# A change to a kernel

A Trainium2 kernel in raw Bass. Each change is traced through the code before it is run; then its result is given, and at the end why.

## The inputs

From the reference program:

~~~python
D_MODEL = 1024
BATCH = 1
SEQ = 256
DEPTH = 1
DEC_BATCH = 8
DEC_SEQ = 16
PAST_LEN = 128
CHUNK = 64
D_RNN = D_MODEL
N_LRU_BLOCKS = 16
LRU_BLOCK = D_RNN // N_LRU_BLOCKS
CONV_WIDTH = 4
LRU_C = 8.0
MLP_CHUNK = 128
N_MLP_GROUPS = 4
MLP_GROUP_DIM = D_MODEL // 8
D_MLP = N_MLP_GROUPS * MLP_GROUP_DIM
SPLITS = (D_RNN, 2 * D_RNN, 2 * D_RNN + D_MLP, 2 * D_RNN + 2 * D_MLP, 2 * D_RNN + 2 * D_MLP + D_MODEL)
N_IN = 2 * D_RNN + 2 * D_MLP + 2 * D_MODEL
N_EXPERTS = 32
TOP_K = 4
D_EXPERT = D_MODEL
SWIGLU_LIMIT = 7.0
SWIGLU_ALPHA = 1.702
MOE_BLOCK = 128
RMS_EPS = 1e-6
LN_EPS = 1e-5
kernel_name = "hawk_gmlp_moe_streaming_step"
_drawn_inputs = setup_inputs
def setup_inputs(seed: int = 0) -> dict:
    key = jax.random.key(seed)
    ks = iter(jax.random.split(key, 40))
    def nrm(shape, scale):
        return jax.random.normal(next(ks), shape, jnp.float32) * scale
    u_a = jax.random.uniform(next(ks), (DEPTH, D_RNN), jnp.float32, minval=0.9, maxval=0.999)
    return {
        "x_prompt": nrm((BATCH, SEQ, D_MODEL), 1.0),
        "x_sample": nrm((DEC_BATCH, DEC_SEQ, D_MODEL), 1.0),
        "state_conv": nrm((DEPTH, DEC_BATCH, CONV_WIDTH - 1, D_RNN), 1.0),
        "state_h": nrm((DEPTH, DEC_BATCH, D_RNN), 0.5),
        "norm1_g": 1.0 + nrm((DEPTH, D_MODEL), 0.02),
        "w_in": nrm((DEPTH, D_MODEL, N_IN), D_MODEL ** -0.5),
        "conv_w": nrm((DEPTH, CONV_WIDTH, D_RNN), CONV_WIDTH ** -0.5),
        "conv_b": nrm((DEPTH, D_RNN), 0.01),
        "w_rg": nrm((DEPTH, N_LRU_BLOCKS, LRU_BLOCK, LRU_BLOCK), LRU_BLOCK ** -0.5),
        "b_rg": nrm((DEPTH, D_RNN), 0.01),
        "w_ig": nrm((DEPTH, N_LRU_BLOCKS, LRU_BLOCK, LRU_BLOCK), LRU_BLOCK ** -0.5),
        "b_ig": nrm((DEPTH, D_RNN), 0.01),
        "lru_lambda": jnp.log(u_a) - jnp.log1p(-u_a),
        "ln_v_g": 1.0 + nrm((DEPTH, D_MLP), 0.02),
        "ln_v_b": nrm((DEPTH, D_MLP), 0.01),
        "w_s": nrm((DEPTH, N_MLP_GROUPS, MLP_CHUNK, MLP_CHUNK), MLP_CHUNK ** -0.5),
        "b_s": 1.0 + nrm((DEPTH, N_MLP_GROUPS, MLP_CHUNK), 0.1),
        "w_proj_a": nrm((DEPTH, D_RNN, D_MODEL), D_RNN ** -0.5),
        "w_proj_b": nrm((DEPTH, D_MLP, D_MODEL), D_MLP ** -0.5),
        "w_out": nrm((DEPTH, D_MODEL, D_MODEL), D_MODEL ** -0.5),
        "norm2_g": 1.0 + nrm((DEPTH, D_MODEL), 0.02),
        "w_router": nrm((DEPTH, D_MODEL, N_EXPERTS), D_MODEL ** -0.5),
        "b_router": nrm((DEPTH, N_EXPERTS), 0.01),
        "w_gate_up": nrm((DEPTH, N_EXPERTS, D_MODEL, 2 * D_EXPERT), D_MODEL ** -0.5),
        "b_gate_up": nrm((DEPTH, N_EXPERTS, 2 * D_EXPERT), 0.01),
        "w_down": nrm((DEPTH, N_EXPERTS, D_EXPERT, D_MODEL), D_EXPERT ** -0.5),
        "b_down": nrm((DEPTH, N_EXPERTS, D_MODEL), 0.01),
        "final_norm_g": 1.0 + nrm((D_MODEL,), 0.02),
    }
def setup_inputs(seed=0):
    import zlib
    import numpy as np
    out = dict(_drawn_inputs(seed))
    spreads = {}
    factors = {'b_rg': 23.801,
     'b_ig': 15.854,
     'ln_v_g': 2.831,
     'ln_v_b': 4.607,
     'b_gate_up': 8.0,
     'b_down': 8.0,
     'final_norm_g': 9.685}
    for name, (base, spread) in spreads.items():
        noise = np.random.default_rng([zlib.crc32(name.encode()), seed]).standard_normal(out[name].shape)
        drawn = base * np.exp(spread * noise) if base else spread * noise
        out[name] = __import__('jax').numpy.asarray(drawn.astype(out[name].dtype))
    for name, factor in factors.items():
        out[name] = (out[name] * factor).astype(out[name].dtype)
    return out
~~~

## The kernel

This version passes the check below. Parts that the changes do not touch are left out, as marked.

~~~python
from contextlib import ExitStack
import concourse.bass as bass
from concourse import mybir
ALU = mybir.AluOpType
ACT = mybir.ActivationFunctionType
F32 = mybir.dt.float32
F32R = mybir.dt.float32r
BF16 = mybir.dt.bfloat16
I32 = mybir.dt.int32
U32 = mybir.dt.uint32
AX_X = mybir.AxisListType.X
P = 128
D = 1024
CB = D // P
# ... lines 15 to 17 left out
TT = T // P
# ... lines 19 to 23 left out
NE = 32
TOPK = 4
LIMIT, ALPHA = 7.0, 1.702
RMS_EPS, LN_EPS = 1e-6, 1e-5
KB = 4
UC = 512
# ... lines 30 to 36 stand in the diff
Z_U = 2
PB_U = Z_U + 2 * NZ
PA_U = PB_U + 2
# ... lines 40 to 50 stand in the diff
OVER_STEP = 2 * SLOTS
OVER_SLOTS = tuple((LOADS[LAST] + m_) % RINGS for m_ in range(EXP_U))
OVER_ROWS = 5
OVER_GROUP = 8
OVER_GROUPS = -(-(T * TOPK // (SLOTS + 1)) // OVER_GROUP)
OVER_N = OVER_GROUP * OVER_GROUPS + 1
COMBINE_BANKS = (4, 6, 4)
def strips(shape):
    w = NE if shape is WIDE else SLOTS
    owner = [x for width, x in shape for _ in range(width // w)]
    return [(w * i, w, x) for i, x in enumerate(owner)]
# ... lines 62 to 72 left out
):
    base = (nc.sbuf_base + 31) // 32 * 32
    with ExitStack() as ctx:
        def at(name, offset, shape, dt=F32):
# ... lines 77 to 86 stand in the diff
        lru_a = at("lru_a", 81920, [P, CB // 2, T])
        wst = at("wst", 88064, [P, 2, MG, P])
# ... lines 89 to 95 left out
        xt = at("xt", 102400, [P, CB, P])
        g1 = at("g1", 106496, [P, 2, UC])
        u1 = at("u1", 110592, [P, 2, UC])
# ... lines 99 to 104 left out
        act_t = at("act_t", 176128, [P, CB, P])
        gate_a = at("gate_a", 151552, [P, CB, T])
        xs = at("xs", 151552, [P, TT, D])
        scale = at("scale", 139264, [P, TT, P])
        bias_hl = at("bias_hl", 114688, [2 * NE, 2 * D], F32R)
# ... lines 110 to 113 left out
        state_in = at("state_in", 172032, [32, D])
        pos_q = at("pos_q", 180224, [P, TT, NE])
        pos_o = at("pos_o", 180608, [P, TT, 1 + 3 * NE])
        iota_t = at("iota_t", 172032, [P, T])
# ... lines 118 to 123 stand in the diff
        gate_now = at("gate_now", 175968, [P, 1])
        pick = at("pick", 186880, [P, TT, P])
        over_eq = at("over_eq", 184320, [1, OVER_ROWS, 3 * NE])
        larger = at("larger", 106496, [P, NE, NE])
        ranked = at("ranked", 110592, [1, NE, NE])
# ... lines 129 to 137 left out
        fnb = at("fnb", 205824, [P, D])
        rows = at("rows", 209920, [ROWS, P])
        ident = at("ident", 210432, [P, P])
# ... lines 141 to 143 left out
        small = at("small", 211488, [P, 320])
# ... lines 145 to 151 left out
        ones_b = at("ones_b", 101504, [P, P], BF16)
        onehot = at("onehot", 101760, [P, NE])
        zero_b = at("zero_b", 98944, [P, UC], BF16)
# ... lines 155 to 174 left out
        groups = at("groups", 189184, [1, OVER_GROUPS])
        group_n = at("group_n", 189216, [1, 1])
# ... lines 177 to 195 stand in the diff
        squared, rstd_in, rstd_out, scale_ready = sem("squared"), sem("rstd_in"), sem("rstd_out"), sem("scale_ready")
        state_turned, state_copied, low_first = sem("state_turned"), sem("state_copied"), sem("low_first")
        rows_turned, rows_copied, xs_turned, xn_high, xn_ready = (
            sem("rows_turned"), sem("rows_copied"), sem("xs_turned"), sem("xn_high"), sem("xn_ready"))
        lam_in, lam_exp, lam_ln_in, lam_ln, lam_ready = (
            sem("lam_in"), sem("lam_exp"), sem("lam_ln_in"), sem("lam_ln"), sem("lam_ready"))
        z_ready, z_evac, conv_done = sem("z_ready"), sem("z_evac"), sem("conv_done")
        gates_mm, gates_read, decay_ready, mult_in, mult_ready, lru_ready, scanned = (
            sem("gates_mm"), sem("gates_read"), sem("decay_ready"), sem("mult_in"), sem("mult_ready"),
            sem("lru_ready"), sem("scanned"))
        vmix_read = sem("vmix_read")
        v_mm, v_read, ln_in, ln_out, v_ready = sem("v_mm"), sem("v_read"), sem("ln_in"), sem("ln_out"), sem("v_ready")
        ws_turned, ws_ready, vmix_mm, yb_ready = sem("ws_turned"), sem("ws_ready"), sem("vmix_mm"), sem("yb_ready")
        pb_mm, pb_read, pa_mm, mrg_ready, wo_mm, y_ready = (
            sem("pb_mm"), sem("pb_read"), sem("pa_mm"), sem("mrg_ready"), sem("wo_mm"), sem("y_ready"))
        st_packed, st_turned, st_ready = sem("st_packed"), sem("st_turned"), sem("st_ready")
        sq2, r2_in, r2_out, xn2_ready, y_turned, yt_ready, wr_loaded, wr_ready = (
            sem("sq2"), sem("r2_in"), sem("r2_out"), sem("xn2_ready"), sem("y_turned"), sem("yt_ready"),
            sem("wr_loaded"), sem("wr_ready"))
        logits_mm, top_ready, top_exp, mask_ready, pos_mm, post_mm, gat3_ready, gtab_ready = (
            sem("logits_mm"), sem("top_ready"), sem("top_exp"), sem("mask_ready"), sem("pos_mm"),
            sem("post_mm"), sem("gat3_ready"), sem("gtab_ready"))
        quarters_mm, quarters_ready = sem("quarters_mm"), sem("quarters_ready")
        gat_ready = sem("gat_ready")
        pick_ready, pick_used, sel_ready, sel_used = (
            sem("pick_ready"), sem("pick_used"), sem("sel_ready"), sem("sel_used"))
        order_ready, table_ready, column_ready, column_seen = (
            sem("order_ready"), sem("table_ready"), sem("column_ready"), sem("column_seen"))
        gathered, xt_ready, tg_ready, pick_tg_ready, out_ready, combined, y_added, gcol_ready = (
            sem("gathered"), sem("xt_ready"), sem("tg_ready"), sem("pick_tg_ready"), sem("out_ready"), sem("combined"),
            sem("y_added"), sem("gcol_ready"))
        wexp_used, gu_mm, clipped, up_clipped, silu_done, act_ready, act_turned, act_t_high, act_t_low = (
            sem("wexp_used"), sem("gu_mm"), sem("clipped"), sem("up_clipped"), sem("silu_done"), sem("act_ready"),
            sem("act_turned"), sem("act_t_high"), sem("act_t_low"))
        out_high, gate_ready = sem("out_high"), sem("gate_ready")
        r3_mean = sem("r3_mean")
# ... lines 232 to 244 stand in the diff
                return win[n % 2][:, :, c * UC:(c + 1) * UC]
            if n < PA_U:
                c = n - PB_U
# ... lines 248 to 259 stand in the diff
            else:
                eng.wait_ge(unit_used, unit + 1)
# ... lines 262 to 264 left out
        def _(sp):
            for t in range(2):
                sp.dma_start(x_in[:, t, :], x_prompt[:, t * P:(t + 1) * P, :].rearrange("o p d -> (o p) d")).then_inc(x_loaded[t], 16)
            sp.dma_start(x_in[:, 2, :], x_sample.rearrange("b s d -> (b s) d")).then_inc(x_loaded[2], 16)
            for r, a in ((G1_R, norm1_g), (CBIAS_R, conv_b), (BRG_R, b_rg), (BIG_R, b_ig), (LAM_R, lru_lambda), (N2_R, norm2_g)):
# ... lines 270 to 276 stand in the diff
                sp.dma_start(raw[:, n % MIX_RING], mix_unit(n)).then_inc(mix_landed[n % MIX_RING], 16)
                if n == 0:
                    sp.dma_start(state_in[0:24, :], state_conv.rearrange("o b k d -> (o b k) d")).then_inc(state_loaded, 16)
                    sp.dma_start(state_in[24:32, :], state_h.rearrange("o b d -> (o b) d")).then_inc(state_loaded, 16)
                if n == PA_U:
                    sp.wait_ge(v_ready, 1)
                    sp.dma_start(new_v_sample.rearrange("o b s d -> (o b s) d"), v[:, 2, :]).then_inc(stored, 16)
# ... lines 284 to 287 left out
            sp.wait_ge(stored, 16)
# ... lines 289 to 302 left out
            sp.dma_start(new_conv_prompt.rearrange("o b k d -> (o b k) d"), state_out[0:3, :]).then_inc(stored, 16)
            sp.dma_start(new_conv_sample.rearrange("o b k d -> (o b k) d"), state_out[3:27, :]).then_inc(stored, 16)
            sp.dma_start(new_h_prompt.rearrange("o b d -> (o b) d"), state_out[27:28, :]).then_inc(stored, 16)
            sp.dma_start(new_h_sample.rearrange("o b d -> (o b) d"), state_out[28:36, :]).then_inc(stored, 16)
# ... lines 307 to 309 left out
            sp.wait_ge(unit_used, MIX_U)
            for n in range(12, RINGS):
# ... lines 312 to 324 stand in the diff
                load_pass(LOADS[it], 0, ranked(it), lambda n: RINGS)
            sp.wait_ge(table_ready, 1)
            groups_on = sp.value_load(cnt_i[0:1, 0:1], min_val=0, max_val=OVER_GROUPS)
            with sp.Fori(0, OVER_GROUPS) as a:
                with sp.If(a < groups_on):
                    for b in range(OVER_GROUP):
# ... lines 331 to 341 stand in the diff
            step = [0]
            def link(ins):
# ... lines 344 to 382 left out
            for k, w in enumerate((w_rg, w_ig)):
                for q in range(2):
                    pool.dma_start(lruw[64 * q:64 * q + 64, k, :, 64 * q:64 * q + 64],
                                   w.rearrange("o (c q) i j -> q i (o c) j", q=2)[q]).then_inc(lruw_loaded, 16)
# ... lines 387 to 392 stand in the diff
            pool.wait_ge(mrg_ready, CB)
# ... lines 394 to 402 left out
            def picks(it, shape):
                pool.wait_ge(column_ready, it)
                pool.sem_inc(column_seen, 1)
                for t in range(TT):
                    s0 = 0
# ... lines 408 to 411 left out
            def one_column(it, table, a):
                pool.wait_ge(pick_used, it)
                pool.tensor_copy(pos_e[:, :, 0:1], table[:, :, bass.ds(a, 1)]).then_inc(column_ready, 1)
            def two_columns(it, a, b):
# ... lines 416 to 425 stand in the diff
                ranks, shape = UNITS[unit]
                ids = [pool.value_load(order_i[0:1, r:r + 1], min_val=0, max_val=NE - 1) for r in ranks]
                if len(ids) == 2:
                    two_columns(it, ids[0], ids[1])
# ... lines 430 to 436 stand in the diff
            pool.wait_ge(order_ready, 1)
            for it in range(1, LAST):
                prepare(it, it)
            pool.wait_ge(table_ready, 1)
            groups_on = pool.value_load(cnt_i[0:1, 0:1], min_val=0, max_val=OVER_GROUPS)
            with pool.Fori(0, OVER_GROUPS) as a:
                with pool.If(a < groups_on):
                    for b in range(OVER_GROUP):
                        r, it = a * OVER_GROUP + b, a * OVER_GROUP + (LAST + b)
                        q = pool.value_load(over_q[0:1, bass.ds(r, 1)], min_val=0, max_val=3 * NE)
                        e = pool.value_load(over_e[0:1, bass.ds(r, 1)], min_val=0, max_val=NE - 1)
                        one_column(it, pos_o, q)
                        picks(it, SOLO)
# ... lines 450 to 455 stand in the diff
                act.wait_ge(mix_landed[n % MIX_RING], 16 * (n // MIX_RING + 1))
                if n >= MIX_SPLIT:
                    act.wait_ge(unit_used, n - MIX_SPLIT + 1)
                act.activation(split_h[:, n % MIX_SPLIT], raw[:, n % MIX_RING], ACT.Copy).then_inc(high_done, 1)
# ... lines 460 to 479 left out
            def evacuate(c):
                for b in range(4):
# ... lines 482 to 488 left out
                    dst, func = {2: (ga[:, b], 0), 3: (ga[:, 4 + b], 0), 4: (u[:, b], 0), 5: (gate_a[:, b], 1),
# ... lines 490 to 509 left out
            def roots(hf):
# ... lines 511 to 535 left out
            def square(k, t):
# ... lines 537 to 540 left out
                act.activation(squares[:, UC * (n % 2):UC * (n % 2) + UC], y[:, t, UC * k:UC * k + UC], ACT.Square,
                               accum_out=rt[:, 48 + n:49 + n]).then_inc(sq2, 1)
            def evacuate_turned(k, t):
                act.wait_ge(y_turned, TT * k + t + 1)
# ... lines 545 to 551 stand in the diff
                evacuate_turned(0, t)
# ... lines 553 to 556 left out
            act.activation(rt[:, 8:10], rt[:, 4:6], ACT.Sqrt).then_inc(r2_out, 1)
            evacuate_turned(1, 1)
            act.wait_ge(quarters_mm, 1)
            act.activation(logits_q[:], ps[:, 3, 0:T], ACT.Copy).then_inc(quarters_ready, 1)
# ... lines 561 to 566 left out
            act.activation(rt[:, 10:11], rt[:, 6:7], ACT.Sqrt).then_inc(r2_out, 1)
# ... lines 568 to 571 left out
            for t in range(TT):
                i_ = act.activation(ex[:, t], lg[:, t], ACT.Exp, bias=rt[:, 16 + t:17 + t])
            i_.then_inc(top_exp, 1)
            def evacuate_tokens(it, halves_):
# ... lines 576 to 587 stand in the diff
                    evacuate_tokens(it + 1, (0,))
                act.wait_ge(act_turned, it * 2 + 1)
                act.activation(act_t[:, 0:4, :].rearrange("p c s -> p (c s)"), ps[:, 0, :], ACT.Copy).then_inc(act_t_high, 1)
                if not last:
                    evacuate_tokens(it + 1, (1,))
                act.wait_ge(gate_ready, it + 1)
                if last:
                    for c in range(2):
                        act.wait_ge(last_mm, c + 1)
                        act.activation(out_h[:, UC * c:UC * c + UC], ps[:, 6 + c, :], ACT.Copy, scale=gate_now[:, 0:1]).then_inc(last_high, 1)
                    return
# ... lines 599 to 611 stand in the diff
                with act.If(a < groups_on):
                    for b in range(OVER_GROUP):
                        experts_pass(a * OVER_GROUP + (LAST + b), a * (OVER_GROUP * EXP_U) + (LOADS[LAST] + b * EXP_U), 1, False)
                act.nop()
            experts_pass(groups_on * OVER_GROUP + LAST, groups_on * (OVER_GROUP * EXP_U) + LOADS[LAST], len(UNITS[LAST][0]), True)
            for n in range(2 * TT):
                c, t = n // TT, n % TT
                act.wait_ge(last_added, n + 1)
                if n >= 2:
                    act.wait_ge(sq3, n - 1)
                act.activation(squares3[:, n % 2], y[:, t, UC * c:UC * c + UC], ACT.Square, accum_out=rt[:, 32 + n:33 + n]).then_inc(sq3, 1)
# ... lines 623 to 628 stand in the diff
            def link(ins):
# ... lines 630 to 632 left out
            def low(n):
                dve.wait_ge(high_done, n + 1)
                dve.tensor_tensor(split_l[:, n % MIX_SPLIT], raw[:, n % MIX_RING],
                                  split_h[:, n % MIX_SPLIT].bitcast(F32), ALU.subtract).then_inc(low_done, 1)
            def token_scale(t):
                dve.wait_ge(rstd_out, t + 1)
                dve.tensor_scalar(scale[:, t, :], ident[:], st8[:, 8 + t:9 + t], None, ALU.mult).then_inc(scale_ready, 1)
# ... lines 640 to 851 left out
            for half in range(2):
                dve.wait_ge(y_turned, 2 * TT)
                dve.tensor_copy(yt[:, 4 + 2 * half:6 + 2 * half, 2 * P:3 * P],
                                ps[:, 6, 256 * half:256 * half + 256].rearrange("p (c t) -> p c t", t=P)).then_inc(yt_ready, 1)
            mean_square(slice(2, 3), 2 * TT, 2)
# ... lines 857 to 865 stand in the diff
            dve.wait_ge(top_exp, 1)
            link(dve.tensor_tensor(ex[:], ex[:], mask[:], ALU.mult))
            link(dve.tensor_reduce(rt[:, 20:20 + TT], ex[:], AX_X, ALU.add))
            link(dve.reciprocal(rt[:, 24:24 + TT], rt[:, 20:20 + TT]))
            link(dve.tensor_tensor(gat[:], ex[:], rt[:, 24:24 + TT].unsqueeze(2).broadcast_to([P, TT, NE]), ALU.mult))
            dve.tensor_scalar(gtab[:, :, :, 0], gat[:], 1.0 / ALPHA, None, ALU.mult).then_inc(gtab_ready, 1)
            dve.tensor_copy(gat3[:], gat[:].unsqueeze(2).broadcast_to([P, TT, 3, NE])).then_inc(gat3_ready, 1)
# ... lines 873 to 881 left out
            def split_of(unit):
                return 96 if UNITS[unit][1] is WIDE else SLOTS
# ... lines 884 to 895 left out
            link(dve.tensor_tensor(ranked[:], rank[0:1].unsqueeze(1).broadcast_to([1, NE, NE]),
                                   iota_s[0:1, 0:NE].unsqueeze(2).broadcast_to([1, NE, NE]), ALU.is_equal))
            link(dve.tensor_tensor(ranked[:], ranked[:], iota_s[0:1, 0:NE].unsqueeze(1).broadcast_to([1, NE, NE]), ALU.mult))
            link(dve.tensor_reduce(order_f[:], ranked[:], AX_X, ALU.add))
# ... lines 900 to 906 stand in the diff
                    i_ = dve.tensor_scalar(cap[:, j], cap[:, 0], float(OVER_STEP * j), None, ALU.add)
# ... lines 908 to 936 left out
            def add_to_tokens(it, t):
# ... lines 938 to 961 stand in the diff
                if not split:
                    dve.wait_ge(gate_ready, it + 1)
                    for c in range(2):
                        dve.wait_ge(last_high, c + 1)
                        dve.scalar_tensor_tensor(out=out_l[:, UC * c:UC * c + UC], in0=ps[:, 6 + c, :], scalar=gate_now[:, 0:1],
                                                 in1=out_h[:, UC * c:UC * c + UC].bitcast(F32), op0=ALU.mult, op1=ALU.subtract).then_inc(last_low, 1)
                    return
                token_gates(it + 1, split)
                dve.wait_ge(gate_ready, it + 1)
                dve.wait_ge(out_high, it + 1)
                dve.scalar_tensor_tensor(out=out_l[:], in0=ps[:, 6:8, :].rearrange("p a b -> p (a b)"), scalar=gate_now[:, 0:1],
# ... lines 973 to 979 stand in the diff
            with dve.Fori(0, OVER_GROUPS) as a:
                with dve.If(a < groups_on):
                    for b in range(OVER_GROUP):
                        experts_pass(a * OVER_GROUP + (LAST + b), a * (OVER_GROUP * EXP_U) + (LOADS[LAST] + b * EXP_U), 1, SLOTS)
                dve.nop()
            last = groups_on * OVER_GROUP + LAST
            experts_pass(last, groups_on * (OVER_GROUP * EXP_U) + LOADS[LAST], len(UNITS[LAST][0]), None)
            dve.wait_ge(y_added, last * TT + TT)
            for n in range(2 * TT):
                c, t = n // TT, n % TT
                dve.wait_ge(last_combined, n + 1)
                dve.tensor_tensor(y[:, t, UC * c:UC * c + UC], y[:, t, UC * c:UC * c + UC], ps[:, 2 * t + c, :], ALU.add).then_inc(last_added, 1)
            for ts in (slice(0, 2), slice(2, 3)):
                n, m = ts.start, ts.stop
                dve.wait_ge(sq3, TT + m)
                link(dve.tensor_tensor(rt[:, 44 + n:44 + m], rt[:, 32 + n:32 + m], rt[:, 32 + TT + n:32 + TT + m], ALU.add))
# ... lines 996 to 1002 stand in the diff
        @block.tensor
        def _(pe):
# ... lines 1005 to 1236 left out
            def add_up(it, first, tiles):
# ... lines 1238 to 1243 left out
                for t in tiles:
                    if t == 2:
                        pe.wait_ge(y_added, it * TT + 1)
                    if first:
# ... lines 1248 to 1286 stand in the diff
                            pe.wait_ge(gat3_ready, 1)
                            for t in range(TT):
                                i_ = pe.transpose(ps[0:3 * NE, 6, t * P:(t + 1) * P], gat3[:, t].rearrange("p k e -> p (k e)"), ident[:])
                            i_.then_inc(post_mm, 1)
                    if k == 1:
                        add_up(it, first, (0, 1))
                    if k == 3:
                        add_up(it, first, (2,))
# ... lines 1295 to 1322 stand in the diff
            groups_on = pe.value_load(cnt_i[0:1, 0:1], min_val=0, max_val=OVER_GROUPS)
            with pe.Fori(0, OVER_GROUPS) as a:
                with pe.If(a < groups_on):
# ... lines 1326 to 1354 left out
    for i, (shape, dtype) in enumerate(_OUTS):
# ... lines 1356 to 1360 left out
~~~

## The check

Each version is built for the chip and then run in the instruction-level simulator with its race detector on. The run must end, and the outputs must be finite and agree with the reference within bounds. A version can fail by a data race, a semaphore race, a deadlock, NaN or inf, wrong values, a read of memory that it has not written, or a refusal by the build. The simulator fills memory that was never written with NaN and refuses most reads of bytes that still belong to an earlier tile. The race detector takes semaphore waits and drains, with what follows from them, as order. Queue order serves between TensorE's matmuls and transposes, except in the row-tile case below; on another engine it does not order a compute instruction's write after an earlier compute instruction's read, whatever the distance. It also counts as data races, when nothing orders them, two engines on one PSUM bank and 32-partition quadrant, reads included; two matmuls from different row tiles of one tiling mode into one bank and quadrant; and two Pool instructions in which different Q7 cores both read or both write the same 16 partitions, the cores being counted from each operand's start partition. A wait on an engine's compute instruction covers its earlier compute instructions. Most reads of SBUF or PSUM bytes last written under another tensor's name are refused, padding included.

## Change 1, to the kernel above

~~~diff
--- before.py
+++ after.py
@@ -30,7 +30,7 @@
 MIX_RING = 2
 MIX_SPLIT = 3
 SLOTS = 64
-RING_AT = (65536, 73728, 81920, 90112, 155648, 163840, 49152, 57344, 0, 24576, 8192, 32768, 16384, 40960, 139264, 147456)
+RING_AT = (65536, 73728, 81920, 90112, 155648, 163840, 49152, 57344, 0, 8192, 16384, 24576, 32768, 40960, 139264, 147456)
 RINGS = len(RING_AT)
 IN_CHUNKS = [5, 0, 1, 2, 3, 4, 6, 7, 8, 9]
 NZ = len(IN_CHUNKS) - 1
@@ -40,11 +40,11 @@
 WO_U = PA_U + 4
 MIX_U = WO_U + 4
 EXP_U = 12
-WIDE_RANK, NARROW_RANK, SOLO_RANKS = 2, NE - 1, (3, 4)
-PAIR_RANKS = [(r, r + 1) for r in range(5, NE - 1, 2)]
-PAIR, SOLO, WIDE = ((64, 0), (64, 1)), ((128, 0),), ((96, 0), (32, 1))
-UNITS = ([((0, 1), PAIR)] + [(r, PAIR) for r in PAIR_RANKS[0:3]] + [((WIDE_RANK, NARROW_RANK), WIDE), (SOLO_RANKS[0:1], SOLO)]
-         + [(r, PAIR) for r in PAIR_RANKS[3:7]] + [(SOLO_RANKS[1:2], SOLO)] + [(r, PAIR) for r in PAIR_RANKS[7:13]])
+WIDE_RANKS, SOLO_RANK, HALF_RANK = ((2, NE - 1), (3, NE - 2)), 4, NE - 3
+PAIR_RANKS = [(r, r + 1) for r in range(5, HALF_RANK - 1, 2)]
+PAIR, SOLO, HALF, WIDE = ((64, 0), (64, 1)), ((128, 0),), ((64, 0), (64, 0)), ((96, 0), (32, 1))
+UNITS = ([((0, 1), PAIR)] + [(r, PAIR) for r in PAIR_RANKS[0:3]] + [(r, WIDE) for r in WIDE_RANKS] + [(r, PAIR) for r in PAIR_RANKS[3:5]]
+         + [((SOLO_RANK,), SOLO)] + [(r, PAIR) for r in PAIR_RANKS[5:10]] + [((HALF_RANK,), HALF)] + [(r, PAIR) for r in PAIR_RANKS[10:12]])
 NU = len(UNITS)
 LAST = NU - 1
 LOADS = [EXP_U * sum(len(r) for r, _ in UNITS[:i_]) for i_ in range(NU + 1)]
@@ -77,10 +77,11 @@
             return nc.alloc_sbuf_tensor_at(name, shape, dt, offset=base + offset)
         def sem(name):
             return ctx.enter_context(nc.semaphore(name))
-        split_h = at("split_h", 0, [P, MIX_SPLIT, KB, UC], F32R)
-        split_l = at("split_l", 24576, [P, MIX_SPLIT, KB, UC], F32R)
+        split = at("split", 0, [P, MIX_SPLIT, 2, KB, UC], F32R)
+        split_h, split_l = split[:, :, 0], split[:, :, 1]
         raw = at("raw", 49152, [P, MIX_RING, KB, UC])
-        wexp = [at(f"wexp{i}", offset, [P, 2 * D]) for i, offset in enumerate(RING_AT)]
+        wtwo = [at(f"wexp{i}", offset, [P, 4 * D]) for i, offset in enumerate(RING_AT[0::2])]
+        wexp = [w[:, 2 * D * i:2 * D * i + 2 * D] for w in wtwo for i in range(2)]
         x_in = at("x_in", 126976, [P, TT, D])
         lru_r = at("lru_r", 65536, [P, CB // 2, T])
         lru_i = at("lru_i", 73728, [P, CB // 2, T])
@@ -118,6 +119,7 @@
         pick_tg = at("pick_tg", 181792, [P, T], F32R)
         wr = at("wr", 173568, [P, CB, NE])
         sel = at("sel", 174592, [2 * NE, P], F32R)
+        sel_up = at("sel_up", 183328, [2 * NE, P], F32R)
         gtab = at("gtab", 175104, [P, TT, NE, 2])
         gcol = at("gcol", 175872, [P, TT, 2, 2])
         tg = at("tg", 175936, [P, 2])
@@ -177,19 +179,22 @@
         over_v = at("over_v", 188416, [1, 3 * NE])
         xn2 = at("xn2", 126976, [P, TT, D])
         squares = at("squares", 201728, [P, D])
+        y_gain = at("y_gain", 131072, [P, D])
         squares3 = at("squares3", 126976, [P, 2, UC])
         lam8 = small[:, 128:152]
         bn = small[:, 152:170].rearrange("p (t k) -> p t k", k=6)
         bnm = small[:, 170:176].rearrange("p (t k) -> p t k", k=2)
         rt = small[:, 192:256]
         n2c = small[:, 256:264]
+        n2p = small[:, 264:272]
         ps = ctx.enter_context(nc.psum_tensor("ps", [P, 8, 512], F32))
         x_loaded, rows_loaded = [sem(f"x_loaded{t}") for t in range(TT)], sem("rows_loaded")
         state_loaded, lruw_loaded, ws_loaded, ln_loaded = sem("state_loaded"), sem("lruw_loaded"), sem("ws_loaded"), sem("ln_loaded")
         late_loaded, y_loaded, bias_loaded = sem("late_loaded"), sem("y_loaded"), sem("bias_loaded")
-        fnb_loaded = sem("fnb_loaded")
+        fnb_loaded, n2p_loaded = sem("fnb_loaded"), sem("n2p_loaded")
         mix_landed = [sem(f"mix_landed{i}") for i in range(MIX_RING)]
         exp_landed = [sem(f"exp_landed{i}") for i in range(RINGS)]
+        last_landed = [[sem(f"last_landed{k}{x}") for x in range(2)] for k in range(2)]
         high_done, low_done, unit_used = sem("high_done"), sem("low_done"), sem("unit_used")
         const_ready, pool_step, dve_step = sem("const_ready"), sem("pool_step"), sem("dve_step")
         zeroed = sem("zeroed")
@@ -232,13 +237,15 @@
         pick_early, xt_first, gates_first = sem("pick_early"), sem("xt_first"), sem("gates_first")
         last_mm, last_high, last_low, last_combined, last_added = (
             sem("last_mm"), sem("last_high"), sem("last_low"), sem("last_combined"), sem("last_added"))
-        sq3, r3_in, r3_out, out_final, stored = (
-            sem("sq3"), sem("r3_in"), sem("r3_out"), [sem(f"out_final{t}") for t in range(TT)], sem("stored"))
+        sq3, gained, r3_in, r3_out, out_final, stored = (
+            sem("sq3"), sem("gained"), sem("r3_in"), sem("r3_out"), [sem(f"out_final{t}") for t in range(TT)], sem("stored"))
         def halves(w):
             return w.rearrange("o (h j p) n -> (o h) p j n", j=KB, p=P)
         win, wpa, wpb, wout = halves(w_in), halves(w_proj_a), halves(w_proj_b), halves(w_out)
-        wgu = w_gate_up.rearrange("o e (k p) n -> (o e) k p n", p=P)
-        wdn = w_down.rearrange("o e (m p k) n -> (o e) m p (k n)", k=2, p=P)
+        wgu = w_gate_up.rearrange("o e (m p k) n -> (o e) m k p n", k=2, p=P)
+        wdn = w_down.rearrange("o e (m p h k) n -> (o e) m h p (k n)", h=2, k=2, p=P)
+        wgu_two = w_gate_up.rearrange("o e (m p k) n -> (o e) m p (k n)", k=2, p=P)
+        wdn_two = w_down.rearrange("o e (m p k) n -> (o e) m p (k n)", k=4, p=P)
         def mix_unit(n):
             if n < PB_U:
                 c = IN_CHUNKS[n // 2]
@@ -248,12 +255,12 @@
                 return wpb[0][:, :, c * UC:(c + 1) * UC]
             w, m = (wpa, n - PA_U) if n < WO_U else (wout, n - WO_U)
             return w[m % 2][:, :, m // 2 * UC:(m // 2 + 1) * UC]
-        def exp_unit(e, m):
-            if m < CB:
-                return wgu[bass.ds(e, 1), m].rearrange("o p n -> (o p) n")
-            return wdn[bass.ds(e, 1), m - CB].rearrange("o p n -> (o p) n")
-        def exp_slot(unit):
-            return wexp[unit % RINGS][:]
+        def exp_one(e, m):
+            return wgu[e, m // 2, m % 2] if m < CB else wdn[e, (m - CB) // 2, m % 2]
+        def exp_two(e, m):
+            if m < CB // 2:
+                return wgu_two[bass.ds(e, 1), m].rearrange("o p n -> (o p) n")
+            return wdn_two[bass.ds(e, 1), m - CB // 2].rearrange("o p n -> (o p) n")
         def wait_part(eng, ready, parts, k, i, unit):
             if i < parts - 1:
                 eng.wait_ge(ready, (parts - 1) * k + i + 1)
@@ -270,7 +277,7 @@
                 sp.dma_start(rows[r:r + CB, :], a.rearrange("o (c p) -> (o c) p", p=P)).then_inc(rows_loaded, 16)
             sp.dma_start(rows[CONVW_R:N2_R, :], conv_w.rearrange("o k (c p) -> (o k c) p", p=P)).then_inc(rows_loaded, 16)
             def load_expert(n):
-                sp.dma_start(exp_slot(n), exp_unit(n % 2, n // 2)).then_inc(exp_landed[n], 16)
+                sp.dma_start(wexp[n][:], exp_one(n % 2, n // 2)).then_inc(exp_landed[n], 16)
             for n in range(MIX_U):
                 if n >= MIX_RING:
                     sp.wait_ge(low_done, n - MIX_RING + 1)
@@ -312,13 +319,16 @@
                 load_expert(n)
             for n in range(RINGS, 2 * EXP_U):
                 sp.wait_ge(wexp_used, n - RINGS + 1)
-                sp.dma_start(exp_slot(n), exp_unit(n % 2, n // 2)).then_inc(exp_landed[n % RINGS], 16)
+                sp.dma_start(wexp[n % RINGS][:], exp_one(n % 2, n // 2)).then_inc(exp_landed[n % RINGS], 16)
             sp.wait_ge(order_ready, 1)
-            def load_pass(unit, later, ids, ring):
-                for n in range(EXP_U * len(ids)):
-                    m, x = n // len(ids), n % len(ids)
-                    sp.wait_ge(wexp_used, later + (unit + n - ring(n) + 1))
-                    sp.dma_start(exp_slot(unit + n), exp_unit(ids[x], m)).then_inc(exp_landed[(unit + n) % RINGS], 16)
+            def load_pass(unit, later, ids, ring, last=False):
+                for n in range(0, EXP_U * len(ids), 2):
+                    m, x, slot = n // 2 // len(ids), n // 2 % len(ids), (unit + n) % RINGS
+                    sp.wait_ge(wexp_used, later + (unit + n - ring(n) + 2))
+                    if last and m == EXP_U // 2 - 1:
+                        sp.dma_start(wexp[slot][:], exp_two(ids[x], m)[:, 0:2 * D]).then_inc(exp_landed[slot], 16)
+                        continue
+                    sp.dma_start(wtwo[slot // 2][:], exp_two(ids[x], m)).then_inc(exp_landed[slot], 16)
             def ranked(it):
                 return [sp.value_load(order_i[0:1, r:r + 1], min_val=0, max_val=NE - 1) for r in UNITS[it][0]]
             for it in range(1, LAST):
@@ -331,11 +341,16 @@
                         e = sp.value_load(over_e[0:1, bass.ds(a * OVER_GROUP + b, 1)], min_val=0, max_val=NE - 1)
                         load_pass(LOADS[LAST], a * (OVER_GROUP * EXP_U) + b * EXP_U, [e], lambda n: EXP_U)
                 sp.nop()
-            load_pass(LOADS[LAST], groups_on * (OVER_GROUP * EXP_U), ranked(LAST), lambda n: EXP_U if n < EXP_U else RINGS)
+            ids = ranked(LAST)
+            load_pass(LOADS[LAST], groups_on * (OVER_GROUP * EXP_U), ids, lambda n: EXP_U if n < EXP_U else RINGS, True)
+            for k in range(2):
+                for x in range(2):
+                    sp.dma_start(wexp[(LOADS[NU] - 3 + 2 * x) % RINGS][:, D * k:D * k + D],
+                                 exp_two(ids[x], EXP_U // 2 - 1)[:, D * (2 + k):D * (3 + k)]).then_inc(last_landed[k][x], 16)
             for t, dst in ((0, y_prompt[:, 0:P, :].rearrange("o p d -> (o p) d")), (1, y_prompt[:, P:2 * P, :].rearrange("o p d -> (o p) d")),
                            (2, y_sample.rearrange("b s d -> (b s) d"))):
                 sp.wait_ge(out_final[t], 1)
-                sp.dma_start(dst, y[:, t, :]).then_inc(stored, 16)
+                sp.dma_start(dst, y_gain[:] if t == 1 else y[:, t, :]).then_inc(stored, 16)
             sp.wait_ge(stored, 8 * 16)
         @block.gpsimd
         def _(pool):
@@ -387,6 +402,7 @@
             pool.dma_start(brb[:], b_router.broadcast_to([P, NE])).then_inc(late_loaded, 16)
             pool.wait_ge(gates_mm, 4)
             pool.dma_start(fnb[:], final_norm_g.rearrange("(o d) -> o d", o=1).broadcast_to([P, D])).then_inc(fnb_loaded, 16)
+            pool.dma_start(n2p.rearrange("p (m k) -> p m k", k=2), norm2_g.rearrange("o (m p k) -> p (o m) k", k=2, p=P)).then_inc(n2p_loaded, 16)
             pool.wait_ge(unit_used, PA_U)
             for k in range(2):
                 pool.dma_start(bias_raw[k * NE:(k + 1) * NE, :], b_gate_up.rearrange("o e n -> (o e) n")).then_inc(bias_loaded, 16)
@@ -416,10 +432,16 @@
                 pool.wait_ge(pick_used, it)
                 pool.tensor_copy(pos_e[:, :, 0:1], pos_q[:, :, bass.ds(a, 1)])
                 pool.tensor_copy(pos_e[:, :, 1:2], pos_q[:, :, bass.ds(b, 1)]).then_inc(column_ready, 1)
-            def gates_and_bias(it, a, b, split):
+            def gates_and_bias(it, a, b, split, half=False):
                 pool.tensor_copy(gcol[:, :, 0:1, :], gtab[:, :, bass.ds(a, 1), :])
                 pool.tensor_copy(gcol[:, :, 1:2, :], gtab[:, :, bass.ds(b, 1), :]).then_inc(gcol_ready, 1)
                 pool.wait_ge(sel_used, it)
+                if half:
+                    pool.memset(sel[:, SLOTS:P].bitcast(F32), 0.0)
+                    pool.memset(sel_up[:, 0:SLOTS].bitcast(F32), 0.0)
+                    pool.tensor_copy(sel[:, 0:SLOTS], onehot[0:2 * NE, bass.ds(a, 1)].broadcast_to([2 * NE, SLOTS]))
+                    pool.tensor_copy(sel_up[:, SLOTS:P], onehot[0:2 * NE, bass.ds(a, 1)].broadcast_to([2 * NE, SLOTS])).then_inc(sel_ready, 1)
+                    return
                 pool.tensor_copy(sel[:, 0:split], onehot[0:2 * NE, bass.ds(a, 1)].broadcast_to([2 * NE, split]))
                 pool.tensor_copy(sel[:, split:P], onehot[0:2 * NE, bass.ds(b, 1)].broadcast_to([2 * NE, P - split])).then_inc(sel_ready, 1)
             def prepare(it, unit):
@@ -430,7 +452,7 @@
                 else:
                     one_column(it, pos_q, ids[0])
                 picks(it, shape)
-                gates_and_bias(it, ids[0], ids[-1], min(shape[0][0], 96))
+                gates_and_bias(it, ids[0], ids[-1], min(shape[0][0], 96), shape is HALF)
             pool.tensor_copy(sel[:].rearrange("p (x s) -> p x s", x=2), onehot[0:2 * NE, 0:2].unsqueeze(2).broadcast_to([2 * NE, 2, SLOTS])).then_inc(sel_ready, 1)
             pool.wait_ge(gtab_ready, 1)
             pool.tensor_copy(gcol[:], gtab[:, :, 0:2, :]).then_inc(gcol_ready, 1)
@@ -450,6 +472,9 @@
                         gates_and_bias(it, e, e, SLOTS)
                 pool.nop()
             prepare(groups_on * OVER_GROUP + LAST, LAST)
+            pool.wait_ge(fnb_loaded, 16)
+            pool.wait_ge(last_added, TT + 2)
+            pool.tensor_tensor(y_gain[:], y[:, 1, :], fnb[:], ALU.mult).then_inc(gained, 1)
         @block.scalar
         def _(act):
             def high(n):
@@ -545,7 +570,8 @@
                 act.activation(yt[:, 4 * k:4 * k + 4, t * P:(t + 1) * P],
                                ps[:, 4 + t, :].rearrange("p (c t) -> p c t", t=P), ACT.Copy).then_inc(yt_ready, 1)
             def normalise(t):
-                act.activation(xn2[:, t, :], y[:, t, :], ACT.Copy, scale=rt[:, 8 + t:9 + t]).then_inc(xn2_ready, 1)
+                act.activation(xn2[:, t, :].rearrange("p (m k q) -> p m k q", k=2, q=P), y[:, t, :].rearrange("p (m q k) -> p m k q", k=2, q=P),
+                               ACT.Copy, scale=rt[:, 8 + t:9 + t]).then_inc(xn2_ready, 1)
             for t in range(TT):
                 square(0, t)
             for t in range(TT):
@@ -576,12 +602,12 @@
                 for k in halves_:
                     act.wait_ge(gathered, it * 2 + (k + 1))
                     for c in range(4):
-                        i_ = act.activation(xt[:, 4 * k + c, :], ps[:, 4 + k, c * P:(c + 1) * P], ACT.Copy, scale=n2c[:, 4 * k + c:4 * k + c + 1])
+                        i_ = act.activation(xt[:, 4 * k + c, :], ps[:, 4 + k, c * P:(c + 1) * P], ACT.Copy, scale=n2p[:, 4 * k + c:4 * k + c + 1])
                     i_.then_inc(xt_ready, 1)
-            def experts_pass(it, used, loads, last):
-                for j in range(2):
+            def experts_pass(it, used, loads, last, half=False):
+                for j in range(1 if half else 2):
                     act.wait_ge(clipped, it * 2 + (j + 1))
-                    act.activation(g1[:, j], g1[:, j], ACT.Silu, scale=ALPHA).then_inc(silu_done, 1)
+                    act.activation(g1[:, j], g1[:, j], ACT.Silu, scale=ALPHA).then_inc(silu_done, 2 if half else 1)
                 if last:
                     act.preload_act_table(ACT.Sqrt)
                 else:
@@ -599,13 +625,14 @@
                 act.wait_ge(wexp_used, used + EXP_U * loads)
                 act.activation(out_h[:], ps[:, 6:8, :].rearrange("p a b -> p (a b)"), ACT.Copy, scale=gate_now[:, 0:1]).then_inc(out_high, 1)
             act.wait_ge(stored, 5 * 16)
+            act.wait_ge(n2p_loaded, 16)
             act.wait_ge(gathered, 2)
             for c in range(4, CB):
-                i_ = act.activation(xt[:, c, :], ps[:, 3, (c - 4) * P:(c - 3) * P], ACT.Copy, scale=n2c[:, c:c + 1])
+                i_ = act.activation(xt[:, c, :], ps[:, 3, (c - 4) * P:(c - 3) * P], ACT.Copy, scale=n2p[:, c:c + 1])
             i_.then_inc(xt_ready, 2)
             act.preload_act_table(ACT.Silu)
             for it in range(LAST):
-                experts_pass(it, LOADS[it], len(UNITS[it][0]), False)
+                experts_pass(it, LOADS[it], len(UNITS[it][0]), False, UNITS[it][1] is HALF)
             act.wait_ge(table_ready, 1)
             groups_on = act.value_load(cnt_i[0:1, 0:1], min_val=0, max_val=OVER_GROUPS)
             with act.Fori(0, OVER_GROUPS) as a:
@@ -623,6 +650,9 @@
             for ts in (slice(0, 2), slice(2, 3)):
                 act.wait_ge(r3_in, 1 if ts.start == 0 else 2)
                 act.activation(rt[:, 40 + ts.start:40 + ts.stop], rt[:, 44 + ts.start:44 + ts.stop], ACT.Sqrt).then_inc(r3_out, 1)
+            act.wait_ge(gained, 1)
+            act.wait_ge(r3_out, 1)
+            act.activation(y_gain[:], y_gain[:], ACT.Copy, scale=rt[:, 41:42]).then_inc(out_final[1], 1)
         @block.vector
         def _(dve):
             step = [0]
@@ -857,9 +887,10 @@
             top_four(2)
             positions(2).then_inc(pick_ready, 1)
             dve.wait_ge(stored, 5 * 16)
+            dve.wait_ge(n2p_loaded, 16)
             dve.wait_ge(gathered, 1)
             for c in range(4):
-                i_ = dve.tensor_scalar(xt[:, c, :], ps[:, 2, c * P:(c + 1) * P], n2c[:, c:c + 1], None, ALU.mult)
+                i_ = dve.tensor_scalar(xt[:, c, :], ps[:, 2, c * P:(c + 1) * P], n2p[:, c:c + 1], None, ALU.mult)
             i_.then_inc(xt_first, 1)
             dve.wait_ge(pos_mm, TT + 1)
             dve.tensor_copy(cnt[:], ps[:, COUNT_BANK, P:P + NE])
@@ -900,7 +931,7 @@
             dve.tensor_copy(order_i[:], order_f[:]).then_inc(order_ready, 1)
             def over_counts():
                 link(dve.memset(cap[:, 0], float(SLOTS)))
-                for r, more in ((WIDE_RANK, 32), (SOLO_RANKS[0], 64), (SOLO_RANKS[1], 64), (NARROW_RANK, -32)):
+                for r, more in [(SOLO_RANK, 64)] + [(r, more) for wide in WIDE_RANKS for r, more in zip(wide, (32, -32))]:
                     link(dve.tensor_scalar(cap[:, 1], rank[:], float(r), float(more), ALU.is_equal, ALU.mult))
                     link(dve.tensor_tensor(cap[:, 0], cap[:, 0], cap[:, 1], ALU.add))
                 for j in range(1, 3):
@@ -938,24 +969,28 @@
                 dve.wait_ge(combined, it * TT + (t + 1))
                 b = COMBINE_BANKS[t]
                 dve.tensor_tensor(y[:, t, :], y[:, t, :], ps[:, b:b + 2, :].rearrange("p a b -> p (a b)"), ALU.add).then_inc(y_added, 1)
-            def experts_pass(it, used, loads, split, table_row=None):
+            def experts_pass(it, used, loads, split, table_row=None, half=False):
                 for t in range(TT):
                     add_to_tokens(it, t)
                 if table_row is not None:
                     over_tables(table_row)
-                for j in range(2):
-                    if j == 0:
+                n = 2 if half else 1
+                for j in range(1 if half else 2):
+                    if j == 0 and not half:
                         dve.wait_ge(gu_mm, it + 1)
                     else:
                         dve.wait_ge(wexp_used, used + CB * loads)
-                    dve.tensor_scalar(g1[:, j], ps[:, j, :], LIMIT, None, ALU.min).then_inc(clipped, 1)
-                    dve.tensor_scalar(u1[:, j], ps[:, 2 + j, :], LIMIT, -LIMIT, ALU.min, ALU.max).then_inc(up_clipped, 1)
+                    dve.tensor_scalar(g1[:, j], ps[:, j, :], LIMIT, None, ALU.min).then_inc(clipped, n)
+                    dve.tensor_scalar(u1[:, j], ps[:, 2 + j, :], LIMIT, -LIMIT, ALU.min, ALU.max).then_inc(up_clipped, n)
                     dve.wait_ge(up_clipped, it * 2 + (j + 1))
                     dve.wait_ge(silu_done, it * 2 + (j + 1))
                     dve.scalar_tensor_tensor(out=u1[:, j], in0=u1[:, j], scalar=1.0, in1=g1[:, j],
-                                             op0=ALU.add, op1=ALU.mult).then_inc(act_ready, 1)
+                                             op0=ALU.add, op1=ALU.mult).then_inc(act_ready, n)
                 dve.wait_ge(act_turned, it * 2 + 2)
-                dve.tensor_copy(act_t[:, 4:8, :].rearrange("p c s -> p (c s)"), ps[:, 1, :]).then_inc(act_t_low, 1)
+                if half:
+                    dve.nop().then_inc(act_t_low, 1)
+                else:
+                    dve.tensor_copy(act_t[:, 4:8, :].rearrange("p c s -> p (c s)"), ps[:, 1, :]).then_inc(act_t_low, 1)
                 dve.wait_ge(tg_ready, it + 1)
                 dve.tensor_scalar(pick_tg[:], iota_t[:], tg[:, 1:2], None, ALU.is_equal).then_inc(pick_tg_ready, 1)
                 dve.tensor_copy(gate_now[:], tg[:, 0:1]).then_inc(gate_ready, 1)
@@ -973,7 +1008,7 @@
                                          in1=out_h[:].bitcast(F32), op0=ALU.mult, op1=ALU.subtract).then_inc(out_ready, 1)
             for it in range(LAST):
                 table_row = OVER_ROWS * (it - 1) if 0 < it <= OVER_N // OVER_ROWS else None
-                experts_pass(it, LOADS[it], len(UNITS[it][0]), split_of(it + 1), table_row)
+                experts_pass(it, LOADS[it], len(UNITS[it][0]), split_of(it + 1), table_row, UNITS[it][1] is HALF)
                 if it == 0:
                     over_counts()
             groups_on = dve.value_load(cnt_i[0:1, 0:1], min_val=0, max_val=OVER_GROUPS)
@@ -996,7 +1031,7 @@
                 link(dve.tensor_scalar(rt[:, 44 + n:44 + m], rt[:, 44 + n:44 + m], 1.0 / D, RMS_EPS, ALU.mult, ALU.add))
                 dve.reciprocal(rt[:, 44 + n:44 + m], rt[:, 44 + n:44 + m]).then_inc(r3_in, 1)
             dve.wait_ge(fnb_loaded, 16)
-            for t, roots in ((0, 1), (1, 1), (2, 2)):
+            for t, roots in ((0, 1), (2, 2)):
                 dve.wait_ge(r3_out, roots)
                 dve.scalar_tensor_tensor(out=y[:, t, :], in0=y[:, t, :], scalar=rt[:, 40 + t:41 + t], in1=fnb[:],
                                          op0=ALU.mult, op1=ALU.mult).then_inc(out_final[t], 1)
@@ -1248,39 +1283,56 @@
                         down_bias(t)
                     else:
                         combine(it - 1, t)
-            def turn(it, j):
+            def turn(it, j, n=1):
                 pe.wait_ge(act_ready, it * 2 + (j + 1))
                 for c in range(4):
-                    rows_ = u1[:, j, 2 * P * (c // 2):2 * P * (c // 2 + 1)].rearrange("p (q k) -> p k q", k=2)[:, c % 2, :]
-                    i_ = pe.transpose(ps[:, j, c * P:(c + 1) * P], rows_, ident[:])
-                i_.then_inc(act_turned, 1)
+                    i_ = pe.transpose(ps[:, j, c * P:(c + 1) * P], u1[:, j].rearrange("p (q k) -> p k q", k=4)[:, c, :], ident[:])
+                i_.then_inc(act_turned, n)
             def experts_pass(it, unit, later, experts, shape, first, last):
-                def landed(n):
-                    slot, turn_ = (unit + n) % RINGS, (unit + n) // RINGS + 1
-                    pe.wait_ge(exp_landed[slot], later * 16 + 16 * turn_ if later is not None and slot in OVER_SLOTS else 16 * turn_)
+                def place(k, x):
+                    if first:
+                        return (unit + experts * k + x) % RINGS
+                    return (unit + 2 * (experts * (k // 2) + x)) % RINGS + k % 2
+                def landed(k):
+                    for x in range(experts):
+                        slot, turn_ = place(k, x), (unit + experts * k) // RINGS + 1
+                        if first:
+                            turn_ = (unit + experts * k + x) // RINGS + 1
+                        else:
+                            turn_ = (unit + 2 * (experts * (k // 2) + x)) // RINGS + 1
+                        pe.wait_ge(exp_landed[slot], later * 16 + 16 * turn_ if later is not None and slot in OVER_SLOTS else 16 * turn_)
+                half = shape is HALF
                 if first:
                     pe.wait_ge(xt_first, 1)
                 else:
                     pe.wait_ge(tg_ready, it + 1)
                     pe.wait_ge(xt_ready, it * 2 + 2)
                 for k in range(CB):
-                    for x in range(experts):
-                        landed(experts * k + x)
+                    if first or k % 2 == 0:
+                        landed(k)
                     if first and k == 4:
                         pe.wait_ge(xt_ready, 2)
-                    for b in (0, 2, 1, 3):
+                    for b in (0, 2) if half else (0, 2, 1, 3):
                         if first and k == 0 and b == 3:
                             pe.wait_ge(xt_ready, 2)
-                        for s0, w, x in strips(shape):
+                        for n, (s0, w, x) in enumerate(strips(shape)):
+                            at_ = UC * (b + n) if half else UC * b
                             i_ = pe.matmul(ps[s0:s0 + w, b, :], xt[:, k, s0:s0 + w],
-                                           wexp[(unit + experts * k + x) % RINGS][:, UC * b:UC * b + UC], start=k == 0, stop=k == CB - 1)
-                        if k == CB - 1 and b == 2:
-                            i_.then_inc(gu_mm, 1)
-                    i_.then_inc(wexp_used, experts)
+                                           wexp[place(k, x)][:, at_:at_ + UC], start=k == 0, stop=k == CB - 1)
+                            if k == CB - 1 and b == 2 and (n == 0 if half else n == len(strips(shape)) - 1):
+                                i_.then_inc(gu_mm, 1)
+                    if first:
+                        i_.then_inc(wexp_used, experts)
+                    elif k % 2 == 1:
+                        i_.then_inc(wexp_used, 2 * experts)
                     if k == 0:
                         pe.wait_ge(sel_ready, it + 1)
-                        for b in range(4):
-                            i_ = pe.matmul(ps[:, b, :], sel[:], bias_hl[:, UC * b:UC * b + UC], start=False, stop=False)
+                        for b in (0, 2) if half else range(4):
+                            if half:
+                                pe.matmul(ps[:, b, :], sel[:], bias_hl[:, UC * b:UC * b + UC], start=False, stop=False)
+                                i_ = pe.matmul(ps[:, b, :], sel_up[:], bias_hl[:, UC * b + UC:UC * b + 2 * UC], start=False, stop=False)
+                            else:
+                                i_ = pe.matmul(ps[:, b, :], sel[:], bias_hl[:, UC * b:UC * b + UC], start=False, stop=False)
                         i_.then_inc(sel_used, 1)
                         if first:
                             token_gates(0, 7)
@@ -1295,28 +1347,37 @@
                 if not last:
                     pe.wait_ge(y_added, it * TT + TT)
                     gather(it + 1)
-                turn(it, 0)
-                turn(it, 1)
+                turn(it, 0, 2 if half else 1)
+                if not half:
+                    turn(it, 1)
                 if not last:
                     token_gates(it + 1)
                 pe.wait_ge(act_t_high, it + 1)
                 pe.wait_ge(act_t_low, it + 1)
+                if half:
+                    pe.matmul(ps[SLOTS:P, 6, :], ones_b[:, 0:SLOTS], zero_b[:], start=True, stop=True)
+                    pe.matmul(ps[0:SLOTS, 7, :], ones_b[:, 0:SLOTS], zero_b[:], start=True, stop=True)
                 for m in range(CB // 2):
-                    for x in range(experts):
-                        landed(experts * (CB + m) + x)
-                    steps = [(kk, c) for kk in range(2) for c in range(2)]
-                    if last and m == CB // 2 - 1:
-                        steps = [(kk, c) for c in range(2) for kk in range(2)]
-                    for kk, c in steps:
+                    if first or m % 2 == 0:
+                        landed(CB + m)
+                    for kk in range(2):
                         k = 2 * m + kk
-                        for s0, w, x in strips(shape):
-                            i_ = pe.matmul(ps[s0:s0 + w, 6 + c, :], act_t[:, k, s0:s0 + w],
-                                           wexp[(unit + experts * (CB + m) + x) % RINGS][:, D * kk + UC * c:D * kk + UC * c + UC],
-                                           start=k == 0, stop=k == CB - 1)
-                        if last and k == CB - 1:
-                            i_.then_inc(last_mm, 1)
-                    if not last or m < CB // 2 - 1:
+                        if last and m == CB // 2 - 1:
+                            for x in range(experts):
+                                pe.wait_ge(last_landed[kk][x], 16)
+                        for c in range(2):
+                            for n, (s0, w, x) in enumerate(strips(shape)):
+                                if half and n != c:
+                                    continue
+                                act_ = act_t[:, k % 4, SLOTS * (k // 4):SLOTS * (k // 4) + SLOTS] if half else act_t[:, k, s0:s0 + w]
+                                i_ = pe.matmul(ps[s0:s0 + w, 6 + c, :], act_, wexp[place(CB + m, x)][:, D * kk + UC * c:D * kk + UC * c + UC],
+                                               start=k == 0, stop=k == CB - 1)
+                            if last and k == CB - 1:
+                                i_.then_inc(last_mm, 1)
+                    if first:
                         i_.then_inc(wexp_used, experts)
+                    elif m % 2 == 1 and not last:
+                        i_.then_inc(wexp_used, 2 * experts)
             for it in range(LAST):
                 experts_pass(it, LOADS[it], None, len(UNITS[it][0]), UNITS[it][1], it == 0, False)
             pe.wait_ge(table_ready, 1)
~~~

### Trace

1. The hunks, in order:
- `RING_AT` reorders slots 9 to 12. `UNITS` gains two WIDE units, one SOLO and one HALF.
- `split` merges `split_h` and `split_l`. `wtwo` pairs ring slots and `wexp` becomes slices of it.
- New `sel_up` at 183328, `y_gain` at 131072, `n2p` in `small[:, 264:272]`, and semaphores `n2p_loaded`, `last_landed`, `gained`.
- The weight views are re-interleaved. `load_pass` loads pairs, and the last unit's tail comes in four pieces.
- Pool gets the `n2p` load, the half branch of `gates_and_bias` and the `y_gain` product.
- ACT gets permuted `normalise`, `n2p` scales, a half pass and the final scaling of token tile 1.
- DVE gets `n2p`, new `cap` entries, a half pass, and loses t = 1 of the final loop.
- PE gets `turn` with k=4, `place`/`landed`, half matmuls in banks 0, 2, 6, 7, and `wexp_used` in steps of two units.

2. Ring layout. The pairs are (65536,73728), (81920,90112), (155648,163840), (49152,57344), (0,8192), (16384,24576), (32768,40960), (139264,147456). Each is 8192 apart, which is 2·D·4 bytes, so a 16384-byte `wtwo` covers exactly its pair. `split` is 3·2·8192 = 49152 bytes; high i is at 16384i, low i at 16384i+8192. Slots 8 to 13 were h0, l0, h1, l1, h2, l2 before and are the same now. Early expert loads therefore overwrite the same split halves as before, though some of their waits are left out.

3. Units. `HALF_RANK` = 29, pairs are 5..28 (12 of them), wide ranks (2,31), (3,30), solo 4, half 29, plus (0,1): 32 ranks. Units: 1+3+2+2+1+5+1+2 = 17, `LAST` = 16, `LOADS[LAST]` = 360, `LOADS[NU]` = 384. Every `LOADS` entry is a multiple of 12, so pairs start on even slots. Capacities: 128 for solo, 96 and 32 for wide, 64 for half, matching `over_counts`.

4. Do weights and activations share one contraction order? Gate/up chunk k holds row 256(k//2)+2p+k%2 in both `exp_one` and `exp_two`. `normalise` writes xn2 column 128(2m+k)+q from y feature 256m+2q+k, and `n2p[p, 2m+k]` is norm2 at 256m+2p+k. They agree. Down: chunk k holds row 512(k//4)+4p+k%4; `turn` takes column 4q+c of bank j, i.e. 512j+4q+c into `act_t[:, 4j+c]`. They agree.

5. Slots. Unit 1, unit=24, two experts: load n=0 goes to slots 8,9 for x=0, n=2 to 10,11 for x=1. `place(0,0)` = 8, `place(1,0)` = 9, `place(0,1)` = 10. Unit 0 still uses (2k+x)%16 with single loads. In later passes only even slots are incremented, and `landed` is called for even k only, with an even slot. Index 24: turn 2; slot 8 got one load in unit 0 and one now, so 32 is right. Over passes add 16 per even slot among 8..14, 0, 2, as `later * 16` expects.

6. Can a load overwrite a slot in use? Load n waits `unit + n - 16 + 2`. At unit 1, n=0 that is 10: indices 8 and 9 are consumed. Later increments are 2·experts after odd k. In the last pass n=12 waits 358, met by 360 (indices 356, 357 used); n=16 waits 362, met by 364 at k=1; n=22 waits 368, met within gate/up, at most 376. No wait needs the dropped last-pass down increments. Over pass n=10 waits 360 at most plus its offset, which the prior pass supplies. No cycle arises.

7. Tail. Last m=5: n=20 and 22 fill slots 12 and 14. Odd slots come from (384-3+2x)%16 = 13 and 15, columns D·k from source columns D(2+k). PE waits `last_landed[kk][x]` before reading `D * kk`. The earlier wait of 368 also covers 13 and 15. Closed.

8. HALF arithmetic. Bank 0 rows 0..63 take gate columns 0..511, rows 64..127 take 512..1023; bank 2 does so for up. The biases match: `sel` fills the lower rows with columns UC·b, `sel_up` the upper with UC·b+UC. After transposing, `act_t[:, c]` holds h[4q+c] in columns 0..63 and h[512+4q+c] in 64..127, and `act_t[:, k % 4, SLOTS*(k//4)...]` picks the right one. Down writes rows 0..63 of bank 6 and 64..127 of bank 7. The other halves are set by the two zero matmuls. Duplicated slots then add disjoint column halves. `picks` internals are left out; the shape gives both strips x=0.

9. Would the zero matmul's `start=True` clear live bits? The Trainium skill's PSUM page puts the clearing at bank × written quadrants; rows 64..127 of bank 6 and rows 0..63 of bank 7 are other quadrants than the sums. `zero_b` ends at 99968, clear of ring slot 3, which ends at 98304. Its writer and other neighbours are left out.

10. HALF semaphores. `clipped`, `up_clipped`, `silu_done`, `act_ready`, `act_turned` go up by 2 in one step; waits at 2it+1 and 2it+2 pass. DVE waits `wexp_used` at used+8, reached at k=7. `gu_mm` goes up once, on n=0; DVE does not use it for that pass, and the earlier increment cannot expose bank 2. The DVE `nop` signals only `act_t_low`, and `act_t[:, 4:8]` is not read. Bank 0 evacuation is guarded by `act_t_high`. Bank 2 is read before `act_ready` by DVE order of completed waits: `up_clipped` is waited on.

11. `sel_up`: `pick_tg` runs 181792+1536 = 183328, so it starts exactly after, and ends at 183840, below `over_eq` at 184320. Memset and copy halves are disjoint and come after the `sel_used` wait. The copy carries `sel_ready` after the memsets on Pool. Writing zeros through `bitcast(F32)` into an F32R operand could meet a builder check; nothing shown says it does, and zero is exact.

12. Final tile 1. `last_added` reaches TT+2 = 5 at n=4, which is c=1, t=1, so both halves of `y[:, 1]` are finished. `y_gain` is 131072..135168; `squares3` ends at 131072. It covers xn2 tile 1, whose last gather precedes `last_added` through PE and DVE. ACT waits `gained` and its own `r3_out`, scales by `rt[:, 41]`, and SP stores it after `out_final[1]`. DVE no longer writes `y[:, 1]`, so Pool's read has no later writer. `stored` still totals 8·16.

13. `n2p` has a dedicated semaphore, waited on by DVE and ACT before first use. Its columns follow `n2c`; whether left-out views share `small[:, 264:272]` cannot be seen.

14. No printed line fails. The riskiest new accesses are the half-filled banks 6 and 7, closed by the two zero matmuls, and the paired ring reads, closed by `landed` on even slots. The remaining risk is the F32 memset of an F32R operand and hidden neighbours. The forecast is a pass.

Verdict before the run: it passes the check (chance of passing: 79 in 100).

### Result

The version passed the check. It also gave the right result on a Trainium2 chip.

## Why change 1 passed

A near version read memory that it had not written, or went out of bounds:

~~~text
RuntimeError: Attempt to read data for sbuf tensor wexp8_59 (id: 16) accessed memory that's potentially conflicting with
  - wtwo4_71 (line 77, 
~~~

From that version to this one:

~~~diff
--- before.py
+++ after.py
@@ -81,6 +81,6 @@
         split_h, split_l = split[:, :, 0], split[:, :, 1]
         raw = at("raw", 49152, [P, MIX_RING, KB, UC])
-        wexp = [at(f"wexp{i}", offset, [P, 2 * D]) for i, offset in enumerate(RING_AT)]
-        wtwo = [at(f"wtwo{i}", offset, [P, 4 * D]) for i, offset in enumerate(RING_AT[0::2])]
+        wtwo = [at(f"wexp{i}", offset, [P, 4 * D]) for i, offset in enumerate(RING_AT[0::2])]
+        wexp = [w[:, 2 * D * i:2 * D * i + 2 * D] for w in wtwo for i in range(2)]
         x_in = at("x_in", 126976, [P, TT, D])
         lru_r = at("lru_r", 65536, [P, CB // 2, T])
~~~

The easiest break is the weight ring, now filled at two widths. Unit 0 loads single slots with `wexp[n][:]`. Later units mostly load pairs with `wtwo[slot // 2][:]`, yet PE always reads through `wexp`, as `wexp[place(k, x)]` or `wexp[place(CB + m, x)]`.

The rule comes from the stated check: most reads of SBUF or PSUM bytes last written under another tensor's name are refused. `wexp = [w[:, 2 * D * i:2 * D * i + 2 * D] for w in wtwo for i in range(2)]` makes each single slot a slice of the pair's tensor, so both widths share one name.

The near version allocated both lists at the same offsets. `RING_AT[8]` is 0, so `wexp8` and `wtwo4` start together. Unit 1 starts at index 24, which is slot 8 and loads through `wtwo[4]`. The message names exactly `wexp8` and `wtwo4`. The refused access is likely the k = 0 gate/up matmul of unit 1, since the message gives no instruction.

The slices are valid because the reordered `RING_AT` puts each even entry 8192 bytes below its odd neighbour. Order is kept by `landed`, which waits on the even slot that a pair load increments, and by `+ 2` in the `wexp_used` wait, which frees both halves first. The tail's odd slots 13 and 15 have `last_landed`.

The trace in hindsight. Step 1 misstates one count: `UNITS` does not gain two WIDE units and a SOLO. WIDE units go from one to two, SOLO units from two to one, PAIR units from 14 to 13, and one HALF unit is added, so the number of units stays 17. Step 3 lists the new units correctly, and nothing later rests on the slip. Recounted: 17 units, `LOADS[LAST]` 360, waits of 10, 358, 362 and 368, tail slots 13 and 15, `sel_up` ending at 183840, `y_gain` 131072 to 135168. Steps 2, 5, 6 and 7 decided it, with layout, counts and reuse of the paired ring. A gap remains: step 2 checked the byte ranges of `wtwo` but never the name under which PE reads them, which the near version's run shows to be fatal. The result settles the doubts of steps 11 and 13, the F32 memset of `sel` and `sel_up` and the `n2p` columns. Steps 8, 9 and 13 leaned in part on left-out lines.

To carry over. When a change makes the loads of a buffer ring wider than its reads, check that both views are slices of one allocation, not two tensors at one offset, besides checking adjacency, landing counts and reuse waits.
